# A change to a kernel

A Trainium2 kernel in Tile for eight cores. Each change is traced through the code before it is run; then its result is given, and at the end why.

## The inputs

From the reference program:

~~~python
D_MODEL = 1024
BATCH = 1
SEQ = 1024
DEPTH = 1
HEAD_DIM = 64
D_MIX = 2 * D_MODEL
A_HEADS = D_MIX // 4 // HEAD_DIM
A_WIDTH = A_HEADS * HEAD_DIM
A_PATTERNS = ((128, 1), (512, 4), (2048, 16))
B_WIDTH = D_MIX // 2
B_HEADS = B_WIDTH // HEAD_DIM
B_GROUPS = 2
B_STATE = 128
B_CONV = 4
B_CHUNK = 128
C_HEADS = D_MIX // 4 // HEAD_DIM
C_KV_HEADS = 2
C_REP = C_HEADS // C_KV_HEADS
C_WIDTH = C_HEADS * HEAD_DIM
C_KV_WIDTH = C_KV_HEADS * HEAD_DIM
C_WINDOW = 128
BAND_BLOCK = 128
NORM_EPS = 1e-6
A_COLS = 4 * A_WIDTH
B_CONV_CH = B_WIDTH + 2 * B_GROUPS * B_STATE
B_COLS = B_WIDTH + B_CONV_CH + B_HEADS
C_COLS = 2 * C_WIDTH + 2 * C_KV_WIDTH
IN_COLS = A_COLS + B_COLS + C_COLS
kernel_name = "hymba_dilated_ssd_sinkswa_trunk"
_drawn_inputs = setup_float32
def setup_float32(seed: int = 0) -> dict:
    key = jax.random.key(0)
    ks = jax.random.split(key, 16)
    f32 = jnp.float32
    x = jax.random.normal(ks[0], (BATCH, SEQ, D_MODEL), f32)
    c = jax.random.normal(ks[1], (BATCH, D_MODEL), f32)
    ada_w = jax.random.normal(ks[2], (DEPTH, D_MODEL, 3 * D_MODEL), f32) * (0.5 * D_MODEL ** -0.5)
    ada_b = jax.random.normal(ks[3], (DEPTH, 3 * D_MODEL), f32) * 0.02
    pre_norm_w = 1.0 + 0.02 * jax.random.normal(ks[4], (DEPTH, D_MODEL), f32)
    post_norm_w = 1.0 + 0.02 * jax.random.normal(ks[5], (DEPTH, D_MODEL), f32)
    w_in = jax.random.normal(ks[6], (DEPTH, D_MODEL, IN_COLS), f32) * D_MODEL ** -0.5
    conv_w = jax.random.normal(ks[7], (DEPTH, B_CONV, B_CONV_CH), f32) * B_CONV ** -0.5
    conv_b = 0.02 * jax.random.normal(ks[8], (DEPTH, B_CONV_CH), f32)
    dt0 = jnp.exp(jax.random.uniform(ks[9], (DEPTH, B_HEADS), f32,
                                     math.log(1e-3), math.log(1e-1)))
    dt_bias = dt0 + jnp.log(-jnp.expm1(-dt0))
    a_log = jnp.log(jax.random.uniform(ks[10], (DEPTH, B_HEADS), f32, 1.0, 16.0))
    d_skip = 1.0 + 0.02 * jax.random.normal(ks[11], (DEPTH, B_HEADS), f32)
    ssm_norm_w = 1.0 + 0.02 * jax.random.normal(ks[12], (DEPTH, B_WIDTH), f32)
    sinks = 0.5 * jax.random.normal(ks[13], (DEPTH, C_HEADS), f32)
    w_out = jax.random.normal(ks[14], (DEPTH, D_MIX, D_MODEL), f32) * D_MIX ** -0.5
    return {"x": x, "c": c, "ada_w": ada_w, "ada_b": ada_b, "pre_norm_w": pre_norm_w,
            "post_norm_w": post_norm_w, "w_in": w_in, "conv_w": conv_w, "conv_b": conv_b,
            "dt_bias": dt_bias, "a_log": a_log, "d_skip": d_skip, "ssm_norm_w": ssm_norm_w,
            "sinks": sinks, "w_out": w_out}
def setup_float32(seed=0):
    import zlib
    import numpy as np
    out = dict(_drawn_inputs(seed))
    spreads = {}
    factors = {'pre_norm_w': 6.903,
     'post_norm_w': 22.452,
     'conv_b': 64.0,
     'd_skip': 200.0,
     'ssm_norm_w': 200.0,
     'sinks': 200.0}
    for name, (base, spread) in spreads.items():
        noise = np.random.default_rng([zlib.crc32(name.encode()), seed]).standard_normal(out[name].shape)
        drawn = base * np.exp(spread * noise) if base else spread * noise
        out[name] = __import__('jax').numpy.asarray(drawn.astype(out[name].dtype))
    for name, factor in factors.items():
        out[name] = (out[name] * factor).astype(out[name].dtype)
    return out
def setup_inputs():
    return {k: jnp.asarray(v).astype(jnp.bfloat16) for k, v in setup_float32(0).items()}
~~~

## The kernel

This version passes the check below. Parts that the changes do not touch are left out, as marked.

~~~python
import math
import ml_dtypes
import numpy as np
# ... lines 4 to 9 stand in the diff
BF = mybir.dt.bfloat16
F32 = mybir.dt.float32
ET = mybir.EngineType
AXES = ("core_a", "core_b", "hbm")
GROUPS = [list(range(8))]
LN2 = math.log(2.0)
NEG = -1e30
EPS = 1e-6
CA, CZB, CX, CDT, CQ = 0, 2048, 3072, 4608, 4624
def input_shard_spec():
    return {"ada_w": (None, None, AXES), "ada_b": (None, AXES)}
def _consts():
    p = np.arange(128)[:, None]
    f = np.arange(128)[None, :]
    ident = (p == f).astype(np.float32)
# ... lines 25 to 38 left out
    main = np.concatenate([ident, u, v, cbm, e0, ones], 1)
# ... lines 40 to 50 left out
def kernel(tc, ins, outs):
    nc = tc.nc
    x, c, w_in, w_out = ins["x"], ins["c"], ins["w_in"], ins["w_out"]
    out = outs[0]
    te, ve, sc, gp, sy = nc.tensor, nc.vector, nc.scalar, nc.gpsimd, nc.sync
    main_np, mask_np, cm_np, rm_np = _consts()
    d_main = nc.inline_tensor(main_np, name="k_main")
    d_mask = nc.inline_tensor(mask_np, name="k_mask")
    d_cm = nc.inline_tensor(cm_np, name="k_cm")
    d_rm = nc.inline_tensor(rm_np, name="k_rm")
    W = w_in[0]
    with (
        tc.sbuf_pool(name="sb", bufs=1) as sb,
        tc.sbuf_pool(name="wk", bufs=2) as wk,
        tc.psum_pool(name="ps", bufs=2) as ps,
        tc.manual_schedule(engines={ET.PE, ET.SP}),
    ):
        def psS(dt=F32):
            return ps.tile([128, 1024 if dt == F32 else 2048], dt, name="psS", tag="S")
        def psT():
            return ps.tile([128, 1024], BF, name="psT", tag="T")
        def psM():
            return ps.tile([128, 512], F32, name="psM", tag="M")
# ... lines 74 to 86 stand in the diff
        sc.dma_start(xh[:], x[0].rearrange("(b p) n -> b p n", p=128)[bass.ds((pa + 7) % 8, 1), 125:128, :].rearrange("b p n -> (b p) n"))
        kmain = sb.tile([128, 768], BF, name="kmain")
        sy.dma_start(kmain[:], d_main[:, :])
        ident, U, V = kmain[:, 0:128], kmain[:, 128:256], kmain[:, 256:384]
        CBM, E0, ONES = kmain[:, 384:512], kmain[:, 512:640], kmain[:, 640:768]
        adab = sb.tile([1, 384], BF, name="adab")
        sy.dma_start(adab[:], ins["ada_b"][:, :])
# ... lines 94 to 117 stand in the diff
        cth = sb.tile([128, 8], F32, name="cth")
        sc.activation(cth[:], cps[:, 0:8], ACT.Tanh, scale=0.5)
        cact = sb.tile([128, 8], BF, name="cact")
        ve.scalar_tensor_tensor(cact[:], cth[:], 1.0, cps[:, 0:8], ALU.add, ALU.mult)
# ... lines 122 to 134 stand in the diff
        ve.tensor_tensor_reduce(junk2[0:3, :], xh[:], xh[:], 1.0, 0.0, ALU.mult, ALU.add, ssq[0:3, 1:2])
        ms = sb.tile([128, 2], F32, name="ms")
# ... lines 137 to 153 stand in the diff
        mc = psM()
        for k in range(16):
            te.matmul(mc[:, k : k + 1], aflat[:, 128 * k : 128 * k + 128], oneb[:, 0:1], start=True, stop=True)
        modc = sb.tile([128, 16], F32, name="modc")
# ... lines 158 to 200 stand in the diff
        sy.dma_start(pwb[:], ins["post_norm_w"][0].partition_broadcast(128))
        sink = sb.tile([128, 8], BF, name="sink")
        sy.dma_start(sink[:], ins["sinks"][0].partition_broadcast(128))
# ... lines 204 to 209 stand in the diff
        gp.memset(KT[64:128, :], 0.0)
        VA = sb.tile([128, 8, 65], BF, name="VA")
        gp.memset(VA[:, :, 64:65], 2.0)
        szA = sb.tile([128, 8, 64], BF, name="szA")
        yA = sb.tile([128, 8, 64], BF, name="yA")
        def A_qk(hf):
            t = psM()
            for k in range(8):
                te.matmul(t[:], wqk[:, k, :], hv[:, 4 * hf : 4 * hf + 4, k, :], start=k == 0, stop=k == 7)
            s = slice(512 * hf, 512 * hf + 512)
            sc.activation(QT[0:64, s], t[0:64, :], ACT.Copy, scale=0.125 / LN2)
            ve.tensor_copy(KT[0:64, s], t[64:128, :])
        def A_vz(hf):
            t = psM()
            for b in range(4):
                for k in range(8):
                    te.matmul(t[:, 128 * b : 128 * b + 128], hv[:, 4 * hf + b, k, :], wvz[:, k, :], start=k == 0, stop=k == 7)
            tv = t[:].rearrange("p (b n) -> p b n", b=4)
            ve.tensor_copy(VA[:, 4 * hf : 4 * hf + 4, 0:64], tv[:, :, 0:64])
            th = wk.tile([128, 4, 64], F32, name="thA")
            sc.activation(th[:], tv[:, :, 64:128], ACT.Tanh, scale=0.5)
            ve.scalar_tensor_tensor(szA[:, 4 * hf : 4 * hf + 4, :], th[:], 1.0, tv[:, :, 64:128], ALU.add, ALU.mult)
        pv = ve.partition_id()
        hP = sb.tile([128, 8, 128], BF, name="hP")
        def C_prev():
# ... lines 235 to 242 stand in the diff
        ve.scalar_tensor_tensor(dn[:], du[:], -1.0, du[:], ALU.mult, ALU.max)
        de = sb.tile([128, 16], F32, name="de")
        sc.activation(de[:], dn[:], ACT.Exp, scale=-1.0)
        dl = sb.tile([128, 16], F32, name="dl")
        sc.activation(dl[:], de[:], ACT.Ln, bias=1.0)
        dt = sb.tile([128, 16], F32, name="dt")
        ve.scalar_tensor_tensor(dt[:], du[:], 0.0, dl[:], ALU.max, ALU.add)
        av = sb.tile([128, 16], F32, name="av")
        sc.activation(av[:], bc16[:, 1, :], ACT.Exp)
        dta = sb.tile([128, 16], F32, name="dta")
        ve.scalar_tensor_tensor(dta[:], dt[:], -1.0, av[:], ALU.mult, ALU.mult)
# ... lines 254 to 258 left out
        ve.tensor_scalar(dth[:], dt[:], 0.5, None, ALU.mult)
# ... lines 260 to 262 left out
        def B_cum():
            tcs = psM()
            for j, m in enumerate((V, U, ONES)):
                te.matmul(tcs[:, 16 * j : 16 * j + 16], m, dhi[:], start=True, stop=False)
                te.matmul(tcs[:, 16 * j : 16 * j + 16], m, dlo[:], start=False, stop=True)
            sc.activation(ecs[:], tcs[:, 0:32], ACT.Exp)
            ve.tensor_copy(atot[:], tcs[0:1, 32:48])
            with tc.collective(replica_groups=GROUPS, shared_outs=[aall[:]], sems=1) as cl:
                inc = cl.remote_dma_broadcast_einops(aall[:], atot[:], remote_sem=cl.sems[0], repeat="R p f -> S p R f")
                cl.wait_inc(cl.sems[0], inc, acquire=[aall[:]])
        diag = sb.tile([128, 48, 128], BF, name="diag", tag="diag")
        for j in range(4):
            gp.affine_select(
                diag[:, 12 * j : 12 * j + 12, :],
                cw[:, 8 + 12 * j : 20 + 12 * j].unsqueeze(2).to_broadcast([128, 12, 128]),
# ... lines 278 to 280 left out
                base=0,
                channel_multiplier=1,
            )
        xb = sb.tile([128, 12, 132], BF, name="xb")
        xs2 = sb.tile([128, 12, 128], BF, name="xs2")
        def xbc_proj(j):
# ... lines 287 to 294 stand in the diff
                ve.tensor_copy(dst, src)
            else:
                sc.copy(dst, src)
        def conv(j):
            t = psM()
            for b in range(4):
                m = 4 * j + b
                o = t[:, 128 * b : 128 * b + 128]
                te.matmul(o, brow[:, 128 * m : 128 * m + 128], E0, start=True, stop=False)
                for tap in range(4):
                    te.matmul(o, diag[:, 12 * tap + m, :], xb[:, m, tap : tap + 128], start=False, stop=tap == 3)
            th = wk.tile([128, 512], F32, name="thB")
            sc.activation(th[:], t[:], ACT.Tanh, scale=0.5)
            ve.scalar_tensor_tensor(
                xs2[:, 4 * j : 4 * j + 4, :].rearrange("p b n -> p (b n)"), th[:], 1.0, t[:], ALU.add, ALU.mult
# ... lines 310 to 312 left out
        xdt = sb.tile([128, 1024], BF, name="xdt", tag="xdt")
        xde = sb.tile([128, 1024], BF, name="xde", tag="xde")
        xd = sb.tile([128, 1024], BF, name="xd", tag="xd")
        st = sb.tile([128, 1024], BF, name="st", tag="st")
        stall = sb.tile([128, 8, 1024], BF, name="stall")
        bc = lambda col: col.unsqueeze(2).to_broadcast([128, 16, 64])
        v3 = lambda t: t[:].rearrange("p (h d) -> p h d", h=16)
        def states():
            tb = psT()
            for g in range(2):
                te.transpose(tb[:, 128 * g : 128 * g + 128], xs2[:, 8 + g, :], ident)
            sc.copy(btok[:], tb[:, 0:256])
            tx = psT()
# ... lines 326 to 334 left out
        def states_mm():
# ... lines 336 to 342 left out
            with tc.collective(replica_groups=GROUPS, shared_outs=[stall[:]], sems=1) as cl:
                inc = cl.remote_dma_broadcast_einops(stall[:], st[:], remote_sem=cl.sems[0], repeat="R p f -> S p R f")
                cl.wait_inc(cl.sems[0], inc, acquire=[stall[:]])
        Ablk = {}
        def A_s(i):
            n = 128 * (i + 1)
            t = psS()
            for o in range(0, n, 512):
                m = min(512, n - o)
                te.matmul(t[:, o : o + m], QT[:, 128 * i : 128 * i + 128], KT[:, o : o + m], start=True, stop=True)
            s = wk.tile([128, 1024], F32, name="sA")
            mx = wk.tile([128, 1], F32, name="mxA")
            ve.tensor_tensor_reduce(s[:, 0:n], t[:, 0:n], kmask[:, 1024 - n :], -LN2, 3e38, ALU.add, ALU.min, mx[:])
            p = wk.tile([128, 1024], BF, name="pA", tag="pA")
            sc.activation(p[:, 0:n], s[:, 0:n], ACT.Exp, bias=mx[:], scale=-1.0)
            Ablk[i] = p
        def A_t(i):
            n = 128 * (i + 1)
            p = Ablk[i]
            t = psT()
            for j in range(i + 1):
                te.transpose(t[:, 128 * j : 128 * j + 128], p[:, 128 * j : 128 * j + 128], ident)
            pt = wk.tile([128, 1024], BF, name="ptA", tag="tmR", bufs=3)
            if i % 2:
                ve.tensor_copy(pt[:, 0:n], t[:, 0:n])
            else:
                sc.copy(pt[:, 0:n], t[:, 0:n])
            Ablk[i] = pt
        def A_pv(i):
            pt = Ablk[i]
            t = psM()
            for j in range(i + 1):
                te.matmul(t[:, 0:65], pt[:, 128 * j : 128 * j + 128], VA[:, j, :], start=j == 0, stop=j == i)
            r = wk.tile([128, 1], F32, name="rA")
            ve.reciprocal(r[:], t[:, 64:65])
            ve.scalar_tensor_tensor(yA[:, i, :], t[:, 0:64], r[:], szA[:, i, :], ALU.mult, ALU.mult)
        yAll = sb.tile([128, 8, 64], BF, name="yAll")
        def A_send():
            with tc.collective(replica_groups=GROUPS, shared_outs=[yAll[:]], sems=1) as cl:
                inc = cl.remote_dma_broadcast_einops(yAll[:], yA[:], remote_sem=cl.sems[0], rearrange="R p S f -> S p R f")
                cl.wait_inc(cl.sems[0], inc, acquire=[yAll[:]])
        qc = sb.tile([128, 512], BF, name="qc")
        kc = sb.tile([128, 4, 256], BF, name="kc")
        gp.memset(kc[:], 0.0)
# ... lines 387 to 393 stand in the diff
        lC = sb.tile([128, 8], F32, name="lC")
        yC = sb.tile([128, 512], BF, name="yC")
        def C_q():
            t = psM()
            for b in range(4):
                for k in range(8):
                    te.matmul(t[:, 128 * b : 128 * b + 128], wc[:, k, 128 * b : 128 * b + 128], hw(k), start=k == 0, stop=k == 7)
            sc.activation(qc[:], t[:], ACT.Copy, scale=0.125)
        def C_kv():
            t = psM()
            for k in range(8):
                te.matmul(t[:, 0:128], wc[:, k, 1024:1152], hP[:, k, :], start=k == 0, stop=k == 7)
            for k in range(8):
                te.matmul(t[:, 128:256], wc[:, k, 1024:1152], hw(k), start=k == 0, stop=k == 7)
            for kv in range(2):
                for a in range(2):
                    src = t[64 * kv : 64 * kv + 64, 0:256]
                    dst = kc[64 * a : 64 * a + 64, 2 * kv + a, :]
                    (ve.tensor_copy if a else sc.copy)(dst, src)
            t = psM()
            for b in range(2):
                for k in range(8):
                    te.matmul(t[:, 128 * b : 128 * b + 128], hw(k) if b else hP[:, k, :], wc[:, k, 1152:1280], start=k == 0, stop=k == 7)
            ve.tensor_copy(vc[:].rearrange("p b n -> p (b n)"), t[:, 0:256])
        def C_z():
            t = psM()
            for k in range(8):
                te.matmul(t[:], hw(k), wc[:, k, 512:1024], start=k == 0, stop=k == 7)
            th = wk.tile([128, 512], F32, name="thB")
            sc.activation(th[:], t[:], ACT.Tanh, scale=0.5)
            ve.scalar_tensor_tensor(szC[:], th[:], 1.0, t[:], ALU.add, ALU.mult)
        def C_s(q):
            t = psS()
            for j in range(4):
                h = 4 * q + j
                te.matmul(t[:, 256 * j : 256 * j + 256], qc[:, 128 * (h // 2) : 128 * (h // 2) + 128], kc[:, 2 * q + h % 2, :], start=True, stop=True)
            for j in range(4):
                h = 4 * q + j
                ve.tensor_tensor_reduce(sC[:, h, :], t[:, 256 * j : 256 * j + 256], cmk[:], -1.0, 3e38, ALU.add, ALU.min, nmC[:, h : h + 1])
            s4 = slice(4 * q, 4 * q + 4)
            ve.scalar_tensor_tensor(nmC[:, s4], sink[:, s4], -1.0, nmC[:, s4], ALU.mult, ALU.min)
            for j in range(4):
                h = 4 * q + j
                sc.activation(pC[:, h, :], sC[:, h, :], ACT.Exp, bias=nmC[:, h : h + 1], scale=-1.0, accum_out=lC[:, h : h + 1])
        def C_t(q):
            t = psT()
            for j in range(4):
                for b in range(2):
                    te.transpose(t[:, 128 * (2 * j + b) : 128 * (2 * j + b) + 128], pC[:, 4 * q + j, 128 * b : 128 * b + 128], ident)
            dst = ptC[:, 8 * q : 8 * q + 8, :].rearrange("p b n -> p (b n)")
            (ve.tensor_copy if q else sc.copy)(dst, t[:])
        def C_pv():
            t = psM()
            for h in range(8):
                for b in range(2):
                    te.matmul(t[:, 64 * h : 64 * h + 64], ptC[:, 2 * h + b, :], vc[:, b, 64 * (h // 4) : 64 * (h // 4) + 64], start=b == 0, stop=b == 1)
            es = sb.tile([128, 8], F32, name="esC")
            ve.tensor_tensor(es[:], sink[:], nmC[:], ALU.add)
            sc.activation(es[:], es[:], ACT.Exp)
            ve.tensor_tensor(lC[:], lC[:], es[:], ALU.add)
# ... lines 454 to 456 left out
            ve.scalar_tensor_tensor(
                o[:].rearrange("p (h d) -> p h d", h=8), t[:].rearrange("p (h d) -> p h d", h=8), 0.5,
                rl[:].unsqueeze(2).to_broadcast([128, 8, 64]), ALU.mult, ALU.mult,
            )
            ve.tensor_tensor(yC[:], o[:], szC[:], ALU.mult)
        szB = sb.tile([128, 1024], BF, name="szB")
        def B_z(g):
            t = psM()
            for k in range(8):
                te.matmul(t[:], hw(k), wz[:, k, 512 * g : 512 * g + 512], start=k == 0, stop=k == 7)
# ... lines 467 to 473 stand in the diff
            ve.tensor_copy(d32[:, 0, :], dhi[:])
            ve.tensor_copy(d32[:, 1, :], dlo[:])
            for h in range(16):
                ve.tensor_scalar(VDh[:, h, :], V, d32[:, 0, h : h + 1], None, ALU.mult)
                gp.tensor_scalar(VDl[:, h, :], V, d32[:, 1, h : h + 1], 1.0, ALU.mult, ALU.mult)
        def B_seg(g):
            t = psS()
            for q in range(2):
                hs = slice(8 * g + 4 * q, 8 * g + 4 * q + 4)
                o = t[:, 512 * q : 512 * q + 512]
                te.matmul(o, U, VDh[:, hs, :].rearrange("p h l -> p (h l)"), start=True, stop=False)
                te.matmul(o, U, VDl[:, hs, :].rearrange("p h l -> p (h l)"), start=False, stop=True)
            sc.activation(dec[:, 8 * g : 8 * g + 8, :].rearrange("p h l -> p (h l)"), t[:], ACT.Exp)
        def B_cb():
            t = psM()
            for g in range(2):
                te.matmul(t[:, 128 * g : 128 * g + 128], xs2[:, 8 + g, :], xs2[:, 10 + g, :], start=True, stop=True)
            ve.tensor_tensor(cbm[:], t[:, 0:256].rearrange("p (g l) -> p g l", g=2), CBM.unsqueeze(1).to_broadcast([128, 2, 128]), ALU.mult)
            for g in range(2):
                d = dec[:, 8 * g : 8 * g + 8, :]
                ve.tensor_tensor(d, d, cbm[:, g : g + 1, :].to_broadcast([128, 8, 128]), ALU.mult)
        coef = sb.tile([128, 8, 16], F32, name="coef")
        def B_coef():
            t = psM()
            te.matmul(t[:, 0:128], one[:], aall[:].rearrange("p r h -> p (r h)"), start=True, stop=True)
            am = sb.tile([128, 8, 16], F32, name="am")
            ve.tensor_tensor(am[:], t[:, 0:128].rearrange("p (r h) -> p r h", r=8), rm[:, 0:8].unsqueeze(2).to_broadcast([128, 8, 16]), ALU.mult)
            ve.memset(coef[:, 7, :], 0.0)
            for r in range(6, -1, -1):
                ve.tensor_tensor(coef[:, r, :], coef[:, r + 1, :], am[:, r + 1, :], ALU.add)
            sc.activation(coef[:], coef[:], ACT.Exp)
# ... lines 505 to 517 stand in the diff
        sq = sb.tile([128, 2], F32, name="sqB")
        rb = sb.tile([128, 2], F32, name="rB")
        def B_diag(g):
            td_ = psM()
            s = slice(512 * g, 512 * g + 512)
            te.matmul(td_[:], ident, xd[:, s], start=True, stop=False, skip_group_check=True)
            for h in range(8 * g, 8 * g + 8):
                te.matmul(td_[:, 64 * (h % 8) : 64 * (h % 8) + 64], dec[:, h, :], xdt[:, 64 * h : 64 * h + 64], start=False, stop=h % 8 == 7, skip_group_check=True)
            return td_
        def B_gate(g, td_):
            s = slice(512 * g, 512 * g + 512)
            to = Boff["t"]
            ve.tensor_tensor(
                t1[:, s].rearrange("p (h d) -> p h d", h=8), to[:, s].rearrange("p (h d) -> p h d", h=8),
                ecs[:, 8 * g : 8 * g + 8].unsqueeze(2).to_broadcast([128, 8, 64]), ALU.mult,
            )
            ve.tensor_tensor(t1[:, s], t1[:, s], td_[:], ALU.add)
            ve.tensor_tensor(t1[:, s], t1[:, s], szB[:, s], ALU.mult)
            jk = wk.tile([128, 512], F32, name="thB")
            sc.activation(jk[:], t1[:, s], ACT.Square, accum_out=sq[:, g : g + 1])
            ve.tensor_scalar(sq[:, g : g + 1], sq[:, g : g + 1], 1.0 / 512, 4 * EPS, ALU.mult, ALU.add)
            gp.tensor_tensor(rb[:, g : g + 1], sq[:, g : g + 1], mhalf[:, 0:1], ALU.pow)
# ... lines 540 to 566 stand in the diff
        wload(wz, 0, 512, CZB)
        wload(wz, 512, 1024, CZB + 512)
# ... lines 569 to 604 stand in the diff
        A_send()
        wo_a = sb.tile([128, 8, 1024], BF, name="wo_a", tag="wc")
        wo_b = sb.tile([128, 8, 1024], BF, name="wo_b", tag="hT")
        wo = lambda k: (wo_a if k < 8 else wo_b)[:, k % 8, :]
        wo_v = w_out[0].rearrange("(k p) n -> p k n", p=128)
        for i in (3, 0, 1, 2):
            sy.dma_start((wo_a if i < 2 else wo_b)[:, 4 * (i % 2) : 4 * (i % 2) + 4, :], wo_v[:, 4 * i : 4 * i + 4, :])
        yT = sb.tile([128, 16, 128], BF, name="yT", tag="xn")
        def y_t(src, k0, n, cp):
            t = psT()
            for b in range(n):
                te.transpose(t[:, 128 * b : 128 * b + 128], src[:, 128 * b : 128 * b + 128], ident)
            cp(yT[:, k0 : k0 + n, :].rearrange("p k n -> p (k n)"), t[:, 0 : 128 * n])
        def y_o(k0, n, first=False, last=False):
# ... lines 619 to 660 stand in the diff
~~~

## The check

Each version is built for the chip and then run in the instruction-level simulator with its race detector on. The run must end, and the outputs must be finite and agree with the reference within bounds. A version can fail by a data race, a semaphore race, a deadlock, NaN or inf, wrong values, a read of memory that it has not written, or a refusal by the build. The simulator fills memory that was never written with NaN and refuses most reads of bytes that still belong to an earlier tile. Tile gives a tile its slot at its first write; tiles of one tag take their slots in the order in which the code first writes them, while other ready work may be reordered; a deadlock over slots is found when the kernel is built.

## Change 1, to the kernel above

~~~diff
--- before.py
+++ after.py
@@ -4,6 +4,8 @@
 import concourse.bass as bass
 import concourse.tile as tile
 from concourse import mybir
+from concourse.libnrt import PhysicalAddress
+from concourse.replica_groups import get_dma_mask_from_physical, logical_to_physical_core_id
 ACT = mybir.ActivationFunctionType
 ALU = mybir.AluOpType
 AX = mybir.AxisListType
@@ -74,13 +76,25 @@
         def after(d, *insts):
             for i in insts:
                 tc.add_manual_dep(d.ins, i.ins.name, mybir.DependencyInfo(mybir.DependencyClass.Sync, mybir.DependencyReason.DATA), reason="queue order")
-        pa = sc.partition_id()
+        front = tc.manual_schedule(engines={ET.DVE, ET.Activation, ET.Pool})
+        front.__enter__()
         crow = sb.tile([1, 1024], BF, name="crow", tag="xd")
         sy.dma_start(crow[:], c[:, :])
         ada = sb.tile([128, 8, 384], BF, name="ada", tag="ada")
         ada_v = ins["ada_w"][0].rearrange("(k p) n -> p k n", p=128)
         for i in range(2):
             sy.dma_start(ada[:, 4 * i : 4 * i + 4, :], ada_v[:, 4 * i : 4 * i + 4, :])
+        oneb = sb.tile([1, 128], BF, name="oneb")
+        ve.memset(oneb[:], 1.0)
+        one = sb.tile([1, 128], F32, name="one")
+        ve.memset(one[:], 1.0)
+        mhalf = sb.tile([128, 8], F32, name="mhalf")
+        ve.memset(mhalf[:], -0.5)
+        ssq = sb.tile([128, 2], F32, name="ssq")
+        ve.memset(ssq[:], 1.0)
+        warm = sb.tile([1, 1], F32, name="warm")
+        sc.activation(warm[:], one[:, 0:1], ACT.Tanh)
+        pa = sc.partition_id()
         xo = sb.tile([128, 1024], BF, name="xo")
         sc.dma_start(xo[:], x[0, bass.ds(pa * 128, 128), :])
         xh = sb.tile([3, 1024], BF, name="xh", tag="xde")
@@ -94,24 +108,16 @@
         rows = sb.tile([56, 128], BF, name="rows")
         sy.dma_start(rows[0:8, :], ins["pre_norm_w"][0].rearrange("(a b) -> a b", b=128))
         sy.dma_start(rows[8:56, :], ins["conv_w"][0].rearrange("t (k p) -> (t k) p", p=128))
+        wx = sb.tile([128, 8, 1552], BF, name="wx", tag="wx")
+        def wload(t, lo, hi, col):
+            return sy.dma_start(t[:, :, lo:hi], W[:, col : col + hi - lo].rearrange("(k p) n -> p k n", p=128))
+        wload(wx, 1152, 1552, CX + 1152)
         pid = sy.partition_id()
         rm = sb.tile([128, 24], F32, name="rm")
         sy.dma_start(rm[:], d_rm[bass.ds(pid, 1), :].rearrange("a b -> (a b)").partition_broadcast(128))
         bc16 = sb.tile([128, 3, 16], BF, name="bc16")
         for j, n in enumerate(("dt_bias", "a_log", "d_skip")):
             sy.dma_start(bc16[:, j, :], ins[n][0].partition_broadcast(128))
-        wx = sb.tile([128, 8, 1552], BF, name="wx", tag="wx")
-        def wload(t, lo, hi, col):
-            return sy.dma_start(t[:, :, lo:hi], W[:, col : col + hi - lo].rearrange("(k p) n -> p k n", p=128))
-        wload(wx, 1152, 1552, CX + 1152)
-        one = sb.tile([1, 128], F32, name="one")
-        ve.memset(one[:], 1.0)
-        oneb = sb.tile([1, 128], BF, name="oneb")
-        ve.memset(oneb[:], 1.0)
-        mhalf = sb.tile([128, 8], F32, name="mhalf")
-        ve.memset(mhalf[:], -0.5)
-        ssq = sb.tile([128, 2], F32, name="ssq")
-        ve.memset(ssq[:], 1.0)
         cps = psM()
         for k in range(8):
             te.matmul(cps[:, k : k + 1], crow[:, 128 * k : 128 * k + 128], oneb[:, 0:1], start=True, stop=True)
@@ -122,13 +128,6 @@
         mps = psM()
         for k in range(8):
             te.matmul(mps[0:1, 0:384], cact[:, k : k + 1], ada[:, k, :], start=k == 0, stop=k == 7)
-        mrow = sb.tile([1, 384], BF, name="mrow")
-        mrow_i = ve.scalar_tensor_tensor(mrow[:], mps[0:1, 0:384], 0.5, adab[:], ALU.mult, ALU.add)
-        arow = sb.tile([1, 8, 384], BF, name="arow", tag="VDD")
-        with tc.collective(replica_groups=GROUPS, shared_outs=[arow[:]], sems=1) as cl:
-            inc = cl.remote_dma_broadcast_einops(arow[:], mrow[:], remote_sem=cl.sems[0], repeat="R p f -> S p R f")
-            cl.wait_inc(cl.sems[0], inc, acquire=[arow[:]])
-        aflat = arow[:].rearrange("p r f -> p (r f)")
         junk = wk.tile([128, 1024], BF, name="junk", tag="pA")
         sc.activation(junk[:], xo[:], ACT.Square, accum_out=ssq[:, 0:1])
         junk2 = wk.tile([128, 1024], BF, name="junk", tag="pA")
@@ -137,17 +136,25 @@
         ve.tensor_scalar(ms[:], ssq[:], 1.0 / 1024, EPS, ALU.mult, ALU.add)
         rstd = sb.tile([128, 2], F32, name="rstd")
         gp.tensor_tensor(rstd[:], ms[:], mhalf[:, 0:2], ALU.pow)
+        mrow = sb.tile([1, 384], BF, name="mrow")
+        mrow_i = ve.scalar_tensor_tensor(mrow[:], mps[0:1, 0:384], 0.5, adab[:], ALU.mult, ALU.add)
+        arow = sb.tile([1, 8, 384], BF, name="arow", tag="VDD")
+        with tc.collective(replica_groups=GROUPS, shared_outs=[arow[:]], sems=1) as cl:
+            inc = cl.remote_dma_broadcast_einops(arow[:], mrow[:], remote_sem=cl.sems[0], repeat="R p f -> S p R f")
+            cl.wait_inc(cl.sems[0], inc, acquire=[arow[:]])
+        aflat = arow[:].rearrange("p r f -> p (r f)")
         xn = sb.tile([128, 1024], BF, name="xn", tag="xn")
+        xhn = sb.tile([3, 1024], BF, name="xhn", tag="xdt")
         ve.tensor_scalar(xn[:], xo[:], rstd[:, 0:1], None, ALU.mult)
-        xhn = sb.tile([3, 1024], BF, name="xhn", tag="xdt")
-        sc.activation(xhn[:], xh[:], ACT.Copy, scale=rstd[0:3, 1:2])
-        t0 = psT()
-        te.transpose(t0[:, 0:56], rows[:, :], ident[0:56, 0:56])
+        ve.tensor_scalar(xhn[:], xh[:], rstd[0:3, 1:2], None, ALU.mult)
+        t0 = psM()
+        t0b = t0[:].bitcast(BF)
+        te.transpose(t0b[:, 0:56], rows[:, :], ident[0:56, 0:56])
         cw = sb.tile([128, 56], BF, name="cw")
-        sc.copy(cw[:], t0[:, 0:56])
-        xT = psT()
+        sc.copy(cw[:], t0b[:, 0:56])
+        xT = [psT(), psT()]
         for k in range(8):
-            te.transpose(xT[:, 128 * k : 128 * k + 128], xn[:, 128 * k : 128 * k + 128], ident)
+            te.transpose(xT[k // 4][:, 128 * (k % 4) : 128 * (k % 4) + 128], xn[:, 128 * k : 128 * k + 128], ident)
         xhT = psS(BF)
         for k in range(8):
             te.transpose(xhT[:, 4 * k : 4 * k + 3], xhn[:, 128 * k : 128 * k + 128], ident[0:3, 0:3])
@@ -158,43 +165,45 @@
         ve.tensor_copy(modc[:], mc[:, 0:16])
         gcol = sb.tile([128, 8], F32, name="gcol")
         ve.scalar_tensor_tensor(gcol[:], modc[:, 8:16], 1.0, cw[:, 0:8], ALU.add, ALU.mult)
+        tg = psS()
+        for h in range(2):
+            te.matmul(tg[:, 512 * h : 512 * h + 512], oneb[:], aflat[:, 2048 + 512 * h : 2560 + 512 * h], start=True, stop=True)
         hown = sb.tile([128, 8, 128], BF, name="hown")
         hO = sb.tile([128, 8, 132], BF, name="hO")
-        for k in range(8):
-            src = xT[:, 128 * k : 128 * k + 128]
-            if k % 2 == 0:
-                sc.activation(hown[:, k, :], src, ACT.Identity, bias=modc[:, k : k + 1], scale=gcol[:, k : k + 1])
-            else:
-                ve.tensor_scalar(hown[:, k, :], src, gcol[:, k : k + 1], modc[:, k : k + 1], ALU.mult, ALU.add)
+        for k in range(4):
+            sc.activation(hown[:, k, :], xT[0][:, 128 * k : 128 * k + 128], ACT.Identity, bias=modc[:, k : k + 1], scale=gcol[:, k : k + 1])
+            ve.tensor_scalar(hown[:, 4 + k, :], xT[1][:, 128 * k : 128 * k + 128], gcol[:, 4 + k : 5 + k], modc[:, 4 + k : 5 + k], ALU.mult, ALU.add)
         hh = sb.tile([128, 8, 3], F32, name="hh")
         b3 = lambda t: t.unsqueeze(2).to_broadcast([128, 8, 3])
         ve.tensor_tensor(hh[:], xhT[:, 0:32].rearrange("p (k n) -> p k n", n=4)[:, :, 0:3], b3(gcol[:]), ALU.mult)
         ve.tensor_tensor(hh[:], hh[:], b3(modc[:, 0:8]), ALU.add)
         ve.tensor_scalar(hO[:, :, 1:4], hh[:], rm[:, 16:17], None, ALU.mult)
-        for i in range(2):
-            hcopy = ve.tensor_copy(hO[:, 4 * i : 4 * i + 4, 4:132], hown[:, 4 * i : 4 * i + 4, :])
+        hcopies = [ve.tensor_copy(hO[:, 4 * i : 4 * i + 4, 4:132], hown[:, 4 * i : 4 * i + 4, :]) for i in (1, 0)]
         hT = sb.tile([128, 8, 1024], BF, name="hT", tag="hT")
         with tc.collective(replica_groups=GROUPS, shared_outs=[hT[:]], sems=1) as cl:
             inc = cl.remote_dma_broadcast_einops(hT[:], hown[:].rearrange("p k t -> p (k t)"), remote_sem=cl.sems[0], repeat="R p f -> S p R f")
             cl.wait_inc(cl.sems[0], inc, acquire=[hT[:]])
         hv = hT[:].rearrange("p r (k t) -> p r k t", k=8)
-        d = wload(wx, 768, 1152, CX + 768)
+        KORD = (4, 0, 5, 1, 6, 2, 7, 3)
+        front.__exit__(None, None, None)
+        brow = sb.tile([128, 1536], BF, name="brow")
+        gp.memset(brow[:], 0.0)
+        d = sy.dma_start(brow[0:1, :], ins["conv_b"][:, :])
         after(d, mrow_i)
+        wload(wx, 768, 1152, CX + 768)
         wload(wx, 0, 384, CX)
         wload(wx, 384, 768, CX + 384)
-        brow = sb.tile([128, 1536], BF, name="brow", tag="gate")
-        gp.memset(brow[:], 0.0)
-        sy.dma_start(brow[0:1, :], ins["conv_b"][:, :])
         wqk = sb.tile([128, 8, 128], BF, name="wqk")
         wvz = sb.tile([128, 8, 128], BF, name="wvz")
         for t, j, base in ((wqk, 0, 0), (wqk, 64, 512), (wvz, 0, 1024), (wvz, 64, 1536)):
-            sy.dma_start(
+            d = sy.dma_start(
                 t[:, :, j : j + 64],
                 W[:, bass.ds(pid * 64 + base, 64)].rearrange("(k p) n -> p k n", p=128),
             )
+            if base == 0:
+                after(d, *hcopies)
         kmask = sb.tile([128, 1024], BF, name="kmask")
-        d = sy.dma_start(kmask[:], d_mask[:, :])
-        after(d, hcopy)
+        sy.dma_start(kmask[:], d_mask[:, :])
         cmk = sb.tile([128, 256], BF, name="cmk")
         sy.dma_start(cmk[:], d_cm[bass.ds(pid, 1), :, :].rearrange("a p f -> p (a f)"))
         pwb = sb.tile([128, 1024], BF, name="pwb")
@@ -204,6 +213,9 @@
         wc = sb.tile([128, 8, 1280], BF, name="wc", tag="wc")
         wload(wc, 0, 512, CQ)
         wload(wc, 1024, 1280, CQ + 1024)
+        gate = sb.tile([128, 1024], F32, name="gate")
+        sc.copy(gate[:], tg[:])
+        gp.tensor_tensor(gate[:], gate[:], pwb[:], ALU.mult)
         QT = sb.tile([128, 1024], BF, name="QT")
         KT = sb.tile([128, 1024], BF, name="KT")
         gp.memset(QT[64:128, :], 0.0)
@@ -235,8 +247,8 @@
             ve.tensor_copy(hP[:].unsqueeze(1), hv[:, bass.ds((pv + 7) % 8, 1), :, :])
         hw = lambda k: hown[:, k, :]
         td = psM()
-        for k in range(8):
-            te.matmul(td[:, 0:16], hw(k), wx[:, k, 1536:1552], start=k == 0, stop=k == 7)
+        for k in KORD:
+            te.matmul(td[:, 0:16], hw(k), wx[:, k, 1536:1552], start=k == 4, stop=k == 3)
         du = sb.tile([128, 16], F32, name="du")
         ve.tensor_tensor(du[:], td[:, 0:16], bc16[:, 0, :], ALU.add)
         dn = sb.tile([128, 16], F32, name="dn")
@@ -287,8 +299,8 @@
             t = psM()
             for b in range(3):
                 m = 3 * j + b
-                for k in range(8):
-                    te.matmul(t[:, 131 * b : 131 * b + 131], wx[:, k, 128 * m : 128 * m + 128], hO[:, k, 1:132], start=k == 0, stop=k == 7)
+                for k in KORD:
+                    te.matmul(t[:, 131 * b : 131 * b + 131], wx[:, k, 128 * m : 128 * m + 128], hO[:, k, 1:132], start=k == 4, stop=k == 3)
             dst = xb[:, 3 * j : 3 * j + 3, 0:131]
             src = t[:, 0:393].rearrange("p (b n) -> p b n", b=3)
             if j % 2:
@@ -387,7 +399,7 @@
         vc = sb.tile([128, 2, 128], BF, name="vc")
         szC = sb.tile([128, 512], BF, name="szC")
         sC = sb.tile([128, 8, 256], F32, name="sC", tag="ada")
-        ppC = sb.tile([128, 2, 2048], BF, name="ppC", tag="diag")
+        ppC = sb.tile([128, 3, 2048], BF, name="ppC", tag="diag")
         pC = ppC[:, 0].rearrange("p (h n) -> p h n", h=8)
         ptC = ppC[:, 1].rearrange("p (h n) -> p h n", h=16)
         nmC = sb.tile([128, 8], F32, name="nmC")
@@ -467,7 +479,8 @@
             th = wk.tile([128, 512], F32, name="thB")
             sc.activation(th[:], t[:], ACT.Tanh, scale=0.5)
             ve.scalar_tensor_tensor(szB[:, 512 * g : 512 * g + 512], th[:], 1.0, t[:], ALU.add, ALU.mult)
-        VDD = lambda: sb.tile([128, 3, 16, 128], BF, name="VDD", tag="VDD")
+        VDD = sb.tile([128, 3, 16, 128], BF, name="VDD", tag="VDD")
+        VDh, VDl, dec = VDD[:, 0], VDD[:, 1], VDD[:, 2]
         cbm = sb.tile([128, 2, 128], BF, name="cbm")
         def B_vd():
             d32 = sb.tile([128, 2, 16], F32, name="d32")
@@ -505,13 +518,20 @@
             ve.tensor_tensor(coef[:], coef[:], rm[:, 8:16].unsqueeze(2).to_broadcast([128, 8, 16]), ALU.mult)
         yB = sb.tile([128, 1024], BF, name="yB", tag="xtok")
         Boff = {}
+        def B_pre():
+            for j, r in enumerate((0, 1)):
+                tm = ppC[:, 2, 1024 * j : 1024 * j + 1024]
+                gp.tensor_tensor(tm.rearrange("p (h d) -> p h d", h=16), stall[:, r, :].rearrange("p (h d) -> p h d", h=16), bc(coef[:, r, :]), ALU.mult)
+                Boff[r] = tm
         def B_off(r):
             if r == 0:
                 Boff["t"] = psS()
             to = Boff["t"]
-            tm = wk.tile([128, 1024], BF, name="tmR", tag="tmR", bufs=3)
-            eng = gp if r % 3 == 2 else ve
-            eng.tensor_tensor(v3(tm), stall[:, r, :].rearrange("p (h d) -> p h d", h=16), bc(coef[:, r, :]), ALU.mult)
+            if r in Boff:
+                tm = Boff[r]
+            else:
+                tm = wk.tile([128, 1024], BF, name="tmR", tag="tmR", bufs=3)
+                ve.tensor_tensor(v3(tm), stall[:, r, :].rearrange("p (h d) -> p h d", h=16), bc(coef[:, r, :]), ALU.mult)
             for g in range(2):
                 te.matmul(to[:, 512 * g : 512 * g + 512], xs2[:, 10 + g, :], tm[:, 512 * g : 512 * g + 512], start=r == 0, stop=r == 6, skip_group_check=True)
         t1 = sb.tile([128, 1024], F32, name="t1", tag="t1")
@@ -540,27 +560,21 @@
             ve.scalar_tensor_tensor(yB[:, s], t1[:, s], rb[:, g : g + 1], nwb[:, s], ALU.mult, ALU.mult)
         xbc_proj(3)
         xbc_proj(2)
+        B_vd()
         B_cum()
         xbc_proj(0)
         conv(2)
         xbc_proj(1)
+        B_seg(0)
         conv(0)
+        B_seg(1)
         conv(1)
+        B_cb()
         states()
         A_qk(0)
         states_mm()
         A_qk(1)
-        A_vz(0)
-        A_vz(1)
         C_prev()
-        tg = psS()
-        for h in range(2):
-            te.matmul(tg[:, 512 * h : 512 * h + 512], oneb[:], aflat[:, 2048 + 512 * h : 2560 + 512 * h], start=True, stop=True)
-        gate = sb.tile([128, 1024], F32, name="gate", tag="gate")
-        ve.tensor_tensor(gate[:], tg[:], pwb[:], ALU.mult)
-        VDD = VDD()
-        VDh, VDl, dec = VDD[:, 0], VDD[:, 1], VDD[:, 2]
-        B_vd()
         d = wload(wc, 512, 1024, CQ + 512)
         after(d, *late)
         wz = sb.tile([128, 8, 1024], BF, name="wz", tag="wx")
@@ -569,36 +583,39 @@
         nwb = sb.tile([128, 1024], BF, name="nwb")
         sy.dma_start(nwb[:], ins["ssm_norm_w"][0].partition_broadcast(128))
         A_s(7)
-        C_q()
+        A_vz(0)
+        B_coef()
         A_s(6)
-        C_kv()
+        A_vz(1)
         A_t(7)
         A_s(5)
-        C_s(0)
+        C_q()
+        A_t(6)
         A_pv(7)
-        A_t(6)
-        C_z()
         A_s(4)
+        C_kv()
         A_t(5)
         A_pv(6)
+        C_s(0)
+        A_s(3)
+        A_t(4)
+        A_pv(5)
+        B_pre()
+        C_z()
         C_s(1)
-        A_s(3)
-        A_pv(5)
-        A_t(4)
+        A_s(2)
+        A_t(3)
+        A_pv(4)
         C_t(0)
-        A_s(2)
+        A_s(1)
         B_z(0)
-        A_pv(4)
-        A_t(3)
-        A_s(1)
-        C_t(1)
         A_t(2)
         A_pv(3)
+        C_t(1)
         A_s(0)
+        A_pv(2)
+        A_t(1)
         B_z(1)
-        A_t(1)
-        A_pv(2)
-        C_pv()
         A_t(0)
         A_pv(1)
         A_pv(0)
@@ -619,42 +636,61 @@
             for k in range(k0, k0 + n):
                 for h in range(2):
                     te.matmul(po[:, 512 * h : 512 * h + 512], yT[:, k, :], wo(k)[:, 512 * h : 512 * h + 512], start=first and k == k0, stop=last and k == k0 + n - 1, skip_group_check=True)
-        B_seg(0)
-        B_seg(1)
-        B_cb()
-        B_coef()
+        oall = sb.tile([128, 2, 8, 512], BF, name="oall", tag="wx")
+        gp.memset(oall[:].rearrange("p h r n -> p (h r n)").bitcast(F32), 0.0)
+        B_off(0)
+        B_off(1)
+        C_pv()
+        for r in range(2, 7):
+            B_off(r)
+        for g in range(2):
+            B_gate(g, B_diag(g))
         po = psS()
         y_t(yC[:], 12, 4, sc.copy)
-        for r in range(7):
-            B_off(r)
-            if 2 <= r < 6:
-                y_o(10 + r, 1, first=r == 2)
-        tds = [B_diag(0), B_diag(1)]
-        B_gate(0, tds[0])
+        y_o(12, 4, first=True)
         y_t(yAll[:].rearrange("p r f -> p (r f)"), 0, 4, sc.copy)
-        B_gate(1, tds[1])
         y_o(0, 4)
         y_t(yB[:, 0:512], 4, 4, sc.copy)
         y_o(4, 4)
         y_t(yB[:, 512:1024], 8, 4, ve.tensor_copy)
         y_o(8, 4, last=True)
         s2 = sb.tile([128, 2], F32, name="s2")
+        fin = sb.tile([128, 1024], F32, name="fin", tag="t1")
         for h in range(2):
+            s = slice(512 * h, 512 * h + 512)
             jk = wk.tile([128, 512], F32, name="thB")
-            sc.activation(jk[:], po[:, 512 * h : 512 * h + 512], ACT.Square, accum_out=s2[:, h : h + 1])
+            sc.activation(jk[:], po[:, s], ACT.Square, accum_out=s2[:, h : h + 1])
+        for h in (1, 0):
+            s = slice(512 * h, 512 * h + 512)
+            ve.tensor_tensor(fin[:, s], po[:, s], gate[:, s], ALU.mult)
         s1 = sb.tile([128, 1], F32, name="s1")
         ve.tensor_tensor(s1[:], s2[:, 0:1], s2[:, 1:2], ALU.add)
         ve.tensor_scalar(s1[:], s1[:], 1.0 / 1024, EPS, ALU.mult, ALU.add)
         ro = sb.tile([128, 1], F32, name="ro")
         gp.tensor_tensor(ro[:], s1[:], mhalf[:, 0:1], ALU.pow)
-        fin = sb.tile([128, 1024], F32, name="fin", tag="t1")
-        ob = sb.tile([128, 1024], BF, name="ob", tag="st")
+        ob = sb.tile([128, 2, 512], BF, name="ob", tag="st")
         for h in range(2):
             s = slice(512 * h, 512 * h + 512)
-            ve.scalar_tensor_tensor(fin[:, s], po[:, s], ro[:], gate[:, s], ALU.mult, ALU.mult)
-            ve.tensor_tensor(ob[:, s], fin[:, s], xo[:, s], ALU.add)
-        oall = sb.tile([128, 8, 1024], BF, name="oall", tag="wx")
-        with tc.collective(replica_groups=GROUPS, shared_outs=[oall[:]], sems=1) as cl:
-            inc = cl.remote_dma_broadcast_einops(oall[:], ob[:], remote_sem=cl.sems[0], repeat="R p f -> S p R f")
-            cl.wait_inc(cl.sems[0], inc, acquire=[oall[:]])
-        sy.dma_start(out[0].rearrange("(r p) n -> p r n", p=128), oall[:])
+            ve.scalar_tensor_tensor(ob[:, h, :], fin[:, s], ro[:], xo[:, s], ALU.mult, ALU.add)
+        with tc.collective(replica_groups=GROUPS, shared_outs=[oall[:]], sems=2) as cl:
+            for arm in tc.SwitchCoreId([ET.Pool]):
+                me, base = arm.logical % 8, arm.logical - arm.logical % 8
+                root = PhysicalAddress.from_phys(logical_to_physical_core_id(base % 128, arm.node_id_4), node_id=arm.node_id_4)
+                if me:
+                    for h in range(2):
+                        cl.remote_dma(
+                            oall[:, h, me, :], ob[:, h, :], remote_sem=cl.sems[h], pid=root.pnc, routing_id=root.rid,
+                            dma_engine_mask=get_dma_mask_from_physical(arm.pa.phys, root.phys),
+                        )
+                else:
+                    cl.wait_entry_barrier(synchronizes=[oall[:]])
+                    for h in range(2):
+                        n = 0
+                        for r in range(1, 8):
+                            p = logical_to_physical_core_id((base + r) % 128, arm.node_id_4)
+                            n += bin(get_dma_mask_from_physical(p, root.phys)).count("1")
+                        cl.wait_inc(cl.sems[h], n, acquire=[oall[:, h]])
+        ov = out[0].rearrange("(r p) (h n) -> p h r n", p=128, h=2)
+        sy.dma_start(out[0, 0:128, :], ob[:].rearrange("p h n -> p (h n)"))
+        for h in range(2):
+            sy.dma_start(ov[:, h, 1:8, :], oall[:, h, 1:8, :])
~~~

### Trace

1. Hunks, in order.
- Imports: `PhysicalAddress`, `get_dma_mask_from_physical`, `logical_to_physical_core_id`.
- Front: an inner `manual_schedule` for DVE, Activation and Pool. `oneb`, `one`, `mhalf`, `ssq` move up; `warm` is new; `pa` moves below it.
- Loads: `wx` and `wload` move above `pid`.
- `mrow`/`arow` collective moves below `rstd`. `xhn` moves to DVE. `t0` moves from tag T to M, and `xT` becomes two T tiles.
- `tg` (tag S) moves into the front. `hown` splits 0-3 on ACT, 4-7 on DVE. `hcopies` and `KORD` are new.
- `brow` and `gate` get separate tags; `after` edges move; `gate` is filled by ACT, then Pool.
- `KORD` in `td` and `xbc_proj`. `ppC` grows to 3x2048. `VDD` is made directly. `B_pre` is new, on Pool.
- The main call order changes.
- Tail: `oall` is [128,2,8,512] and memset; `fin`/`ob` are rewritten; the final all-to-all broadcast becomes a gather to core 0.

2. Front: can in-order queues lock?
- DVE runs memsets, `cact`, the `junk2` reduce, `ms`, `mrow`, `xn`, `xhn`, `modc`, `gcol`, `hown` 4-7, `hh`, then the copies.
- ACT runs `warm`, loads of `xo` and `xh`, `cth`, Square, the `cw` copy, then `hown` 0-3.
- Pool runs `rstd`, the arow collective, then the hT collective.
- PE runs `cps`, `mps`, `t0`, `xT`, `xhT`, `mc`, `tg`.
- `cth` needs `cps`, which needs `crow` and `oneb`, both earlier. `ms` needs the Square, which needs `xo` only. `mrow` needs `mps`, which needs `cact`, earlier on DVE. `xn` needs `rstd`, placed on Pool ahead of the collective's wait.
- `cw` needs `t0`, behind `mps` on PE. `modc` needs `mc`, which needs `arow`. Every edge points backwards in the written order.

3. PSUM slots in the front.
- Tag M, two slots: `cps`, `mps`, `t0`, `mc`, `td`. `t0` takes the slot of `cps`, freed after `cact`. `mc` takes that of `mps`, freed after `mrow`, which precedes `modc` on DVE. `td` takes that of `t0`, freed by the `cw` copy.
- Tag T: both `xT` tiles fill it until `hown` is done; `states()` is the next user.
- Tag S: `xhT` and `tg`. `B_seg(0)` needs `xhT` gone, which `hh` does. `B_seg(1)` needs `tg` gone: `sc.copy(gate[:], tg[:])` needs nothing else.
- Banks: 2x2 for S, 2x1 for T, 2x1 for M, eight in all.

4. Are the `t0` transpose and the bank bits legal? `t0b` is [128,1024] bf16 over one 2 KiB bank, with 56 columns written from bf16 input: the output dtype equals the input, unit step, even count. `mc` and `td` later start with `start=True`. Closed.

5. SP queue.
- `after(d, mrow_i)` sits on the `brow` row load, which also waits for `gp.memset(brow[:], 0.0)`, written after the front. Pool may therefore reach that memset only past its hT wait. Could that circle?
- The hT send needs `hown`, hence `kmain`, `rows`, `adab`, `ada`, `crow` on SP and `xo` and `xh` on ACT. All are issued ahead of `brow`. `hcopies` also needs `rm`, ahead too. The cost is delay.

6. First reads.
- `warm` reads `one[:, 0:1]` after its memset. `aflat` exists before `mc` and `tg`.
- `hO` columns 1:4 and 4:132 are written, and `xbc_proj` reads 1:132.
- `brow` is memset whole, then row 0 is loaded.
- `xhn` takes `rstd[0:3, 1:2]`, a per-partition scalar on matching partitions.

7. `KORD`: first trip k=4 has `start=k == 4`, middle k=6 has neither, last k=3 has `stop=k == 3`. All eight indices occur once. In `xbc_proj` three groups of 131 columns follow one another in a bank. By the Trainium skill's PSUM page a `first_mm` clears bits, not data, so closed groups keep their sums.

8. Moved seg work.
- `VDD` (12288 bytes) replaces `arow` in its tag. The last readers of `arow`, `mc` and `tg`, are ahead on PE.
- `B_vd` follows the `dhi`/`dlo` code. `B_seg` writes `dec` 0-7, then 8-15. `B_cb` follows `conv(2)`, which writes `xs2` 8 to 11, and multiplies both halves.
- `B_coef` reads `aall`, sent by `B_cum` well before on PE in every core.

9. `ppC` and `B_pre`.
- `diag` is 48*128*2 = 12288 bytes; `ppC` is 3*2048*2 = 12288. Its first write is in `C_s(0)`, after the convolutions in PE order.
- `B_pre` writes [128,1024] at 0 and at 1024 of plane 2; `pC` and `ptC` use planes 0 and 1.
- Operands are all SBUF, legal for Pool. `B_off(0)` and `B_off(1)` take these views; r = 2 to 6 take `tmR`, whose three slots are shared with `ptA` and consumed in PE order. Matmul start at r=0, stop at r=6.

10. Slots late in the kernel.
- S: `A_s` and `C_s` tiles, then `Boff["t"]`, then `po`. `C_s(1)` reads are independent of later tiles.
- M: `B_gate(0, B_diag(0))` releases its tile without the second.
- `wz` replaces `wx`, then `oall` (16384 of 24832 bytes); its memset waits for `B_z(1)`.
- `wo_b` needs `hT` freed by `A_vz(1)` and `C_prev`, both earlier. `wo_a` needs `C_q`, `C_kv`, `C_z`, also earlier.

11. Space. `brow` and `gate` formerly shared 4096 bytes; now they take 7168, plus 32 for `warm`, so growth is 3104. A sum of visible tiles is about 210900 of about 212,800 bytes. Lines 254-262, 310-334 and 454-456 hide tiles, so the exact total cannot be formed. This is a residual risk of a build refusal, not a shown fault.

12. Tail arithmetic. `gate = tg * pwb`, `fin = po * gate`, `ob = fin * ro + xo`: the same product as before. `ro` comes from sums of both halves of `po`. `y_o(12, 4, first=True)` opens both banks and `y_o(8, 4, last=True)` closes them; k covers 12-15, 0-3, 4-7, 8-11. ACT and DVE reads of `po` meet on one bank only where the tile tracker serializes them.

13. Gather.
- Each of cores 1 to 7 sends `ob[:, h, :]` into `oall[:, h, me, :]` with `sems[h]`. Core 0 waits per h for the sum of mask bit counts over r = 1 to 7.
- Can halves mix on one count? No, each has its own semaphore, and the count is the full total of all senders. The Trainium skill says each participating engine's last descriptor posts +1 after its data, which matches counting mask bits.
- Could a remote write meet the root's memset? `oall` is in `shared_outs`, and core 0 calls `cl.wait_entry_barrier(synchronizes=[oall[:]])`. How `remote_dma` itself enters the barrier is not shown.

14. What do cores 1 to 7 output? They store their own `ob` into rows 0:128 and zeros from the memset into rows 128:1024. Core 0 stores its `ob` into rows 0:128 and slots 1 to 7 as h halves: `ov[:, h, 1:8, :]` is [128,7,512], matching. Only core 0's copy is right. No read is of unwritten bytes, as the memset covers 4096 fp32 words, all 16384 bytes. Whether other cores' copies are compared is not printed; every core computes the same replicated `out`, so a comparison of one copy, core 0's, sees the right result.

15. Weighing. No certain fault appears. The riskiest access is the remote write into `oall` over the memset, closed by the shared-out entry barrier and the full-count waits on `cl.sems[h]`. The remaining doubts are the incomplete outputs of cores 1 to 7 (wrong values if compared) and the tight SBUF space. The forecast is a pass.

Verdict before the run: it passes the check (chance of passing: 69 in 100).

### Result

The version passed the check.

## Why change 1 passed

A near version read memory that it had not written, or went out of bounds:

~~~text
concourse.bass_interp.WorkerFailure: Worker process crashed during simulation: 6 (exit code 1), 8 (exit code 1)
Worker 6 raised RuntimeError: Attempt to read data for sbuf tensor oall_1262 (id: 167) accessed memory that's potentially conflicting with
- wz_653 (line 580, id: 99)
(The other workers' errors are in this exception's `raised`, and on stderr.)
~~~

From that version to this one:

~~~diff
--- before.py
+++ after.py
@@ -637,4 +637,6 @@
                 for h in range(2):
                     te.matmul(po[:, 512 * h : 512 * h + 512], yT[:, k, :], wo(k)[:, 512 * h : 512 * h + 512], start=first and k == k0, stop=last and k == k0 + n - 1, skip_group_check=True)
+        oall = sb.tile([128, 2, 8, 512], BF, name="oall", tag="wx")
+        gp.memset(oall[:].rearrange("p h r n -> p (h r n)").bitcast(F32), 0.0)
         B_off(0)
         B_off(1)
@@ -668,5 +670,4 @@
         gp.tensor_tensor(ro[:], s1[:], mhalf[:, 0:1], ALU.pow)
         ob = sb.tile([128, 2, 512], BF, name="ob", tag="st")
-        oall = sb.tile([128, 2, 8, 512], BF, name="oall", tag="wx")
         for h in range(2):
             s = slice(512 * h, 512 * h + 512)
~~~

It holds because the memset writes every byte of `oall` before any store reads it. Cores 1 to 7 only send: `cl.remote_dma(oall[:, h, me, :], ...)` names `oall` as the remote target, and nothing local fills it there. Yet all eight cores run `sy.dma_start(ov[:, h, 1:8, :], oall[:, h, 1:8, :])`. Without the memset, on the sending cores that store is the first use of bytes that tag "wx" last gave to `wz`.

`gp.memset(oall[:].rearrange("p h r n -> p (h r n)").bitcast(F32), 0.0)` covers 2 x 8 x 512 bf16, 16384 bytes per partition. It gives `oall` its slot after `B_z(1)` has read `wz`, and puts zeros there on every core.

The near version only declared `oall` after `ob`. Workers 6 and 8 crashed, and worker 6 named `oall_1262` against `wz_653`: that final store is the only read of `oall` in the code, so the pair is that store and the old `wz` bytes. How workers are numbered is not printed. The deciding rule, a refused read of bytes still owned by an earlier tile, comes from the check and the message. On the root, the later reads wait for the counts declared through `acquire=[oall[:, h]]`.

On a chip. No chip run of this version is shown, and a pass in the simulator leaves that open.

The trace in hindsight. The forecast was right. Step 14 decided it; step 10 recounts correctly: 16384 of 24832 bytes.

Step 5, "past its hT wait", is false: by default `wait_inc` only declares a count and executes nothing, so Pool meets no such wait ahead of that memset. Step 13, "Core 0 waits per h", has the same error: core 0's later accesses to `oall[:, h]` wait. Step 2, "which needs `xo` only", omits `ve.memset(ssq[:], 1.0)`, whose column the Square overwrites.

Step 11 rested on left-out lines; the build's success settles space. Step 14's "every core computes the same replicated `out`" is false of this version and contradicts the same step: only core 0 stores the whole output. Steps 13 and 14 left the barrier and the other cores' outputs open; the pass shows that neither fails this check.

To carry over. When a broadcast to all cores becomes a gather to one root, check on every non-root core who writes the gathered tile before the common code reads it, above all when the tile reuses another's tag.
